# Two-layer YOCO transformer forward pass with retention, latent attention and MLPs

A Trainium2 kernel in Tile, and a series of changes to it. Each change is traced through the code, then its result is given.

The kernel is one unrolled instruction stream over 256 tokens. Weight chunks are loaded by `nc.sync.dma_start` into `raw` and split into high and low parts `wh` and `wl`, and TensorE forms each weight product from two or three matmuls into PSUM banks. `gemm_pair` multiplies 2 by 2 block matrices and replaces eight block products by seven wherever `kinds` marks an input that has a sums tile from `with_sums`. A Python queue driven by `later`, `tick` and `need` decides where in the code each follow-up step (rotation, transposes, normalisation, residual add) is written. Tile derives the semaphores from the data accesses, and each tag's fixed number of slots (14 `f2k`, 24 `act`, 2 `tp`, 4 `acc`) is handed out in the order of first writes.

## The inputs

The reference program's inputs, by name, type and shape:

~~~text
x: float32 [1, 256, 2048]
positions: int32 [1, 256]
norm_mix: float32 [2, 2048]
norm_mlp: float32 [2, 2048]
ret_w_in: float32 [1, 2048, 12288]
ret_w_out: float32 [1, 4096, 2048]
kv_norm_in: float32 [2048]
mla_w_kv_down: float32 [2048, 576]
mla_kv_norm: float32 [512]
mla_w_kv_up: float32 [512, 4096]
mla_k_nope_norm: float32 [128]
mla_k_pe_norm: float32 [64]
mla_w_dq: float32 [1, 2048, 1536]
mla_q_norm: float32 [1, 1536]
mla_w_uq: float32 [1, 1536, 3072]
mla_q_nope_norm: float32 [1, 128]
mla_q_pe_norm: float32 [1, 64]
mla_w_o: float32 [1, 2048, 2048]
mlp_w1: float32 [2, 2048, 8192]
mlp_w2: float32 [2, 8192, 2048]
~~~

## The kernel

This version passes the check below. Parts that the changes do not touch are left out, as marked.

~~~python
import itertools
import math
from contextlib import ExitStack
import numpy as np
import concourse.bass as bass
import concourse.tile as tile
from concourse import mybir
from concourse._compat import with_exitstack
F32 = mybir.dt.float32
F32R = mybir.dt.float32r
BF16 = mybir.dt.bfloat16
I32 = mybir.dt.int32
AF = mybir.ActivationFunctionType
ALU = mybir.AluOpType
AX = mybir.AxisListType
PSUM = bass.MemoryType.PSUM
class Firsts:
    def __init__(self, pairs):
        self.pairs = pairs
    def __len__(self):
        return len(self.pairs)
    def __getitem__(self, i):
        return self.pairs[i][0]
P = 128
NT = 2
S = NT * P
D = 2048
KD = D // P
NB = 4
EPS = 1e-6
RH, RDK, RDV = 8, 256, 512
NOPE, ROPE, MV, KVR, QR = 128, 64, 128, 512, 1536
KV_NBS, Q_NB = (320, 256), 384
GROUPS = (4, 4, 4, 4)
SEVEN = (3, 5, 7)
QUERY, FOUR = (3, 4, 6, 7), (3, 5, 6, 7)
PI = math.pi
G_MIX0, G_MLP0, G_KV, G_MIX1, G_MLP1 = 0, 16, 32, 48, 64
G_CKV, G_CQ, G_KN, G_QN, G_ALL = 80, 84, 96, 97, 98
C_INVR, C_INVM, C_MASK, C_ID, C_ALL = 0, 128, 160, 544, 672
MAGIC = 1.5 * 2.0**23
MAGIC_HI = 1.5 * 2.0**35
def _pi_parts():
    two_pi = 2 * PI
    c1 = round(two_pi * 2**9) / 2**9
    c2 = round((two_pi - c1) * 2**23) / 2**23
    return c1, c2, two_pi - c1 - c2
@with_exitstack
def yoco(ctx: ExitStack, tc: tile.TileContext, a):
    nc = tc.nc
    pool = ctx.enter_context(tc.tile_pool(name="sb", bufs=1))
    psum = ctx.enter_context(tc.tile_pool(name="ps", bufs=1, space=PSUM))
    def f2k(shape, name, dtype=F32):
        return pool.tile([P, *shape], dtype, tag="f2k", bufs=14, name=name)
    def small(w, name):
        return pool.tile([P, w], F32, tag="small", bufs=36, name=name)
    def shaped(t, shape):
        v = t[:, : math.prod(shape)]
        return v.rearrange("p (a b) -> p a b", a=shape[0]) if len(shape) == 2 else v
    def bank(tag, shape, name):
        t = psum.tile([P, 512], F32, tag=tag, bufs=4 if tag == "acc" else 2, name=name)
        return shaped(t, shape)
    def two_banks(name):
        return psum.tile([P, 2, 512], F32, tag="at", bufs=1, name=name)
    def act_tile(name, dtype=F32R):
        return pool.tile([P, 2, 2, S], dtype, tag="act", bufs=24, name=name)
    queue = []
    clock, count = [0], itertools.count()
    def later(n, fn):
        queue.append((clock[0] + n, next(count), fn))
    def run_first():
        i = min(range(len(queue)), key=lambda i: queue[i][:2])
        due, _, fn = queue.pop(i)
        fn()
    def tick():
        clock[0] += 1
        while queue and min(q[0] for q in queue) <= clock[0]:
            run_first()
    def need(items, n):
        while len(items) < n:
            run_first()
    gains = pool.tile([P, G_ALL], F32, name="gains")
    cst = pool.tile([P, C_ALL], F32, name="cst")
    pos_i = pool.tile([P, NT], I32, name="pos_i")
    gpe = pool.tile([P, 2 * ROPE], F32, name="gpe")
# ... lines 86 to 88 left out
    neg_half = pool.tile([P, 16], F32, name="neg_half")
# ... lines 90 to 92 left out
    dram = ctx.enter_context(tc.tile_pool(name="dr", bufs=1, space=bass.MemoryType.DRAM))
    x_home = [[dram.tile([P, 512], F32, name=f"xh_{t}_{b}") for b in range(NB)] for t in range(NT)]
    x = [[None] * NB for t in range(NT)]
    def x_tiles(name):
        def bring(b):
            both = act_tile(f"x_{name}{b}", F32)
            for t in range(NT):
                x[t][b] = both[:, t].rearrange("p i s -> p (i s)")
                nc.gpsimd.dma_start(x[t][b], x_home[t][b])
        for b in range(NB):
            later(2 * b, lambda b=b: bring(b))
    def to_home(c, p):
        for j in range(2):
            for t in range(NT):
                for part in c[t][j]:
                    nc.gpsimd.dma_start(x_home[t][2 * p + j], part, accum_op=ALU.add)
    def into_x(done, c, p):
        for j in range(2):
            later(2 * j, lambda j=j: done(2 * p + j, [c[t][j] for t in range(NT)]))
    def gain(col):
        return gains[:, col : col + 1]
    def rstd(total, n, w, name):
        m = small(w, f"{name}_m")
        nc.gpsimd.tensor_scalar(m, total, 1.0 / n, EPS, op0=ALU.mult, op1=ALU.add)
        r = small(w, f"{name}_r")
        nc.gpsimd.tensor_tensor(r, m, neg_half[:, :w], op=ALU.pow)
        return r
    def rstds(total, sizes, name):
        w = total.free_size()
        m, r = small(w, f"{name}_m"), small(w, f"{name}_r")
        view = m.rearrange("p (t i h) -> p t i h", t=NT, i=len(sizes))
        for i, n in enumerate(sizes):
            nc.vector.tensor_scalar(view[:, :, i], total[:, :, i], 1.0 / n, EPS, op0=ALU.mult, op1=ALU.add)
        nc.gpsimd.tensor_tensor(r, m, neg_half[:, :w], op=ALU.pow)
        return r.rearrange("p (t i h) -> p t i h", t=NT, i=len(sizes))
    def square_sum(src, acc, name):
        junk = pool.tile([P, 512], BF16, tag="junk", bufs=1, name=f"{name}_sq")
        nc.scalar.activation(junk[:, : src.free_size()], src, AF.Square, accum_out=acc)
    def split(h, l, src, scale=None):
        if scale is None:
            nc.scalar.copy(h, src)
            nc.vector.tensor_tensor(l, src, h.bitcast(F32), op=ALU.subtract)
        else:
            nc.scalar.activation(h, src, AF.Copy, scale=scale)
            nc.vector.scalar_tensor_tensor(
                l, src, scale, h.bitcast(F32), op0=ALU.mult, op1=ALU.subtract
            )
    def split_act(v, src, scales=(None, None)):
        if scales == (None, None):
            split(v[:, :, 0], v[:, :, 1], src)
        else:
            for j in range(2):
                split(v[:, j, 0], v[:, j, 1], src[:, j], scales[j])
    def transposed(srcs, name):
        tp = bank("tp", [2, S], name)
        for j in range(2):
            for t in range(NT):
                nc.tensor.transpose(tp[:, j, t * P : (t + 1) * P], srcs(t, j), ident)
        return tp
    def stream(w, chunk, cols, name, use, done=None, before=None):
        raw = pool.tile([P, 2048], F32, tag="raw", bufs=3, name=f"{name}_raw")
        if before is None:
            nc.sync.dma_start(raw[:, :cols], w[chunk])
        n = cols // 2
        for half in range(2):
            wh = pool.tile([P, 1024], F32R, tag="wh", bufs=5, name=f"{name}_wh{half}")
            wl = pool.tile([P, 1024], F32R, tag="wl", bufs=5, name=f"{name}_wl{half}")
            cuts = 1
            if before is not None:
                cuts = 1 if half else 2
                m = n // cuts
                for i in range(cuts):
                    lo = half * n + i * m
                    nc.sync.dma_start(raw[:, lo : lo + m], w[chunk][:, lo : lo + m])
                    if i == 0:
                        before(half)
            m = n // cuts
            for i in range(cuts):
                lo = half * n + i * m
                split(wh[:, i * m : (i + 1) * m], wl[:, i * m : (i + 1) * m], raw[:, lo : lo + m])
            use(half, wh, wl)
        if done is not None:
            queue.append((clock[0] + 1, -1, done))
        tick()
    def piece(w, chunk, acc, act, g, nk, nb, name, before=None, done=None):
        if before is None:
            need(act, 2 * g + 2)
        def use(half, wh, wl):
            for j in range(2):
                k = g * 4 + half * 2 + j
                rh, rl = (v[:, j * nb : (j + 1) * nb] for v in (wh, wl))
                for t in range(NT):
                    ah, al = (act[k // 2][:, j, i, t * P : (t + 1) * P] for i in range(2))
                    nc.tensor.matmul(acc[t], ah, rh, start=k == 0, stop=False)
                    nc.tensor.matmul(acc[t], ah, rl, start=False, stop=False)
                    nc.tensor.matmul(acc[t], al, rh, start=False, stop=k == nk - 1)
        stream(
            w, chunk, 4 * nb, f"{name}{g}", use, done and (lambda: done(acc)),
            before and (lambda half: before(2 * g + half)),
        )
    def gemm_t(w, chunk0, act, nk, name, done):
        acc = accs(512, name)
        n = nk // 8
        for g in range(n):
            need(act, 4 * g + 4)
            def use(half, wh, wl):
                for j in range(4):
                    k = g * 8 + half * 4 + j
                    a = act[k // 2][:, k % 2]
                    for f in range(2):
                        cols = slice(j * 256 + f * P, j * 256 + (f + 1) * P)
                        def low():
                            nc.tensor.matmul(acc[f][:, 0:S], wl[:, cols], a[:, 0], start=False, stop=False)
                        if k > 0:
                            low()
                        nc.tensor.matmul(
                            acc[f], wh[:, cols], a.rearrange("p i s -> p (i s)"), start=k == 0, stop=k == nk - 1
                        )
                        if k == 0:
                            low()
            stream(w, chunk0 + g, 2048, f"{name}{g}", use, (lambda: done(acc)) if g == n - 1 else None)
    def quad(w, chunk, x, mm, name):
        raw = pool.tile([P, 2048], F32, tag="raw", bufs=3, name=f"{name}_raw")
        nc.sync.dma_start(raw, w[chunk])
        v, more = x
        def a(t, k):
            return [v[:, k, i, t * P : (t + 1) * P] for i in range(2)]
        def s(n):
            return [more[:, n // 2, i, n % 2 * P : (n % 2 + 1) * P] for i in range(2)]
        def parts(src, n, part):
            wh = pool.tile([P, 1024], F32R, tag="wh", bufs=5, name=f"{name}_wh{part}")
            wl = pool.tile([P, 1024], F32R, tag="wl", bufs=5, name=f"{name}_wl{part}")
            split(wh[:, : n * 512], wl[:, : n * 512], src)
            return [[i[:, j * 512 : (j + 1) * 512] for i in (wh, wl)] for j in range(n)]
        if more is None:
            b11, b22 = parts(raw[:, 0:1024], 2, 0)
            mm("c11", a(0, 0), b11)
            mm("c21", a(1, 0), b11)
            mm("c12", a(0, 1), b22)
            mm("c22", a(1, 1), b22)
            b12, b21 = parts(raw[:, 1024:], 2, 1)
            mm("c12", a(0, 0), b12)
            mm("c22", a(1, 0), b12)
            mm("c11", a(0, 1), b21)
            mm("c21", a(1, 1), b21)
            return
        b11, b22 = parts(raw[:, 0:1024], 2, 0)
        u = [pool.tile([P, 2, 512], F32, tag="us", bufs=2, name=f"{name}_u{i}") for i in range(2)]
        nc.vector.tensor_tensor(
            u[0], raw[:, 0:1024].rearrange("p (i n) -> p i n", i=2),
            raw[:, 1024:1536].unsqueeze(1).to_broadcast([P, 2, 512]), op=ALU.add,
        )
        nc.vector.tensor_tensor(u[1][:, 0], u[0][:, 0], raw[:, 512:1024], op=ALU.add)
        nc.vector.tensor_tensor(u[1][:, 1], u[1][:, 0], raw[:, 1536:], op=ALU.add)
        mm("p1", a(0, 0), b11)
        mm("c12", s(3), b22)
        (b21,) = parts(raw[:, 1536:], 1, 1)
        mm("c11", a(0, 1), b21)
        u2, u4 = parts(u[1].rearrange("p i n -> p (i n)"), 2, 2)
        mm("c21", a(1, 1), u4)
        mm("p6", s(2), u2)
        u1, u3 = parts(u[0].rearrange("p i n -> p (i n)"), 2, 3)
        mm("p5", s(1), u1)
        mm("p7", s(0), u3)
    def gemm_pair(w, chunk0, act, kinds, name, done):
        made = {}
        total, count = {}, {}
        for seven in kinds:
            for key in ("c11", "c12", "c21"):
                total[key] = total.get(key, 0) + (1 if seven else 2)
            for key in ("p1", "p5", "p6", "p7") if seven else ("c22", "c22"):
                total[key] = total.get(key, 0) + 1
        def get(key):
            if key not in made:
                if key in ("p6", "p7"):
                    both = two_banks(f"{name}_p67")
                    made["p6"], made["p7"] = both[:, 0], both[:, 1]
                else:
                    made[key] = bank("tp" if key[0] == "p" else "acc", [512], f"{name}_{key}")
            return made[key]
        def mm(key, lhs, rhs):
            dst, n = get(key), count.get(key, 0)
            count[key] = n + 1
            (ah, al), (bh, bl) = lhs, rhs
            nc.tensor.matmul(dst, ah, bh, start=n == 0, stop=False)
            nc.tensor.matmul(dst, ah, bl, start=False, stop=False)
            nc.tensor.matmul(dst, al, bh, start=False, stop=n == total[key] - 1)
        for i in range(len(kinds)):
            need(act, i + 1)
            v, more = act[i]
            quad(w, chunk0 + i, (v, more if kinds[i] else None), mm, f"{name}{i}")
            if i == len(kinds) - 1:
                queue.append((clock[0] + 1, -1, lambda: pair_out(made, name, done)))
            tick()
    def pair_out(c, name, done):
# ... lines 288 to 294 left out
        def rest():
            nc.vector.tensor_tensor(v, o["p5"], v, op=ALU.subtract)
            nc.vector.tensor_tensor(o["p5"], o["p5"], u, op=ALU.subtract)
            done([[(o["c11"], o["p1"]), (o["c12"], v)], [(o["c21"], u), (o["c22"], o["p5"])]])
        later(1, rest)
    def summed(c):
        for row in c:
            for block in row:
                nc.vector.tensor_tensor(block[0], block[0], block[1], op=ALU.add)
        return [[block[0] for block in row] for row in c]
    def with_sums(blocks, name):
        blocks = blocks.rearrange("p j (t n) -> p (j t) n", t=NT)
        sums = f2k([4, P], f"{name}_sum")
        nc.vector.tensor_tensor(sums[:, 0:2], blocks[:, 0:2], blocks[:, 1:4:2], op=ALU.subtract)
        nc.vector.tensor_tensor(sums[:, 2], sums[:, 1], blocks[:, 0], op=ALU.subtract)
        nc.vector.tensor_tensor(sums[:, 3], blocks[:, 2], sums[:, 2], op=ALU.add)
        more = act_tile(f"{name}_more")
        split_act(more, sums.rearrange("p (j t) n -> p j (t n)", j=2))
        return more
    def accs(nb, name):
        return [bank("acc", [nb], f"{name}_acc{t}") for t in range(NT)]
    def gemm(w, chunk0, act, nk, nb, name, done, before=None):
        acc = accs(nb, name)
        n = nk // 4
        for g in range(n - 1):
            piece(w, chunk0 + g, acc, act, g, nk, nb, name, before)
        last_piece(w, chunk0, acc, act, nk, nb, name, done, before)
    def last_piece(w, chunk0, acc, act, nk, nb, name, done, before=None):
        g = nk // 4 - 1
        piece(w, chunk0 + g, acc, act, g, nk, nb, name, before, done)
    def gemm_blocks(w, chunk_of, w_pair, act, nk, name, done):
        n = nk // 4
        parts = Firsts(act)
        first = [accs(512, f"{name}{b}") for b in range(2)]
        for b in range(2):
            for g in range(n - 1):
                need(act, 2 * g + 2)
                piece(w, chunk_of(b) + g, first[b], parts, g, nk, 512, f"{name}{b}")
        for b in range(2):
            need(act, 2 * n)
            last_piece(w, chunk_of(b), first[b], parts, nk, 512, f"{name}{b}", lambda acc, b=b: done(b, acc))
        gemm_pair(w_pair, 0, act, [k in FOUR for k in range(8)], f"{name}p", lambda c: into_x(done, c, 1))
    def x_block_t(blocks, b, g0s, outs, name, sums):
        for k2 in range(2):
            tp = transposed(
                lambda t, j: blocks[t][:, (2 * k2 + j) * P : (2 * k2 + j + 1) * P], f"{name}_tp{b}{k2}"
            )
            for g0, out in zip(g0s, outs):
# ... lines 343 to 353 left out
                else:
                    split_act(v, tp, scales)
                    out.append((v, None))
    def x_rstd(ss, name):
        r = []
        for t in range(NT):
            tot = small(1, f"{name}_tot{t}")
            nc.vector.reduce_sum(tot, ss[t], axis=AX.X)
            r.append(rstd(tot, D, 1, f"{name}{t}"))
        return r
    def add_to_x(acc, b, ss, name):
        for t in range(NT):
            for part in acc[t] if isinstance(acc[t], tuple) else (acc[t],):
                nc.vector.tensor_tensor(x[t][b], part, x[t][b], op=ALU.add)
            if ss is not None:
                square_sum(x[t][b], ss[t][:, b : b + 1], f"{name}_{t}{b}")
    def into_next(ss, g0s, outs, r, name, sums=()):
        def done(b, acc):
            add_to_x(acc, b, ss, name)
            blocks = [x[t][b] for t in range(NT)]
            for t in range(NT):
                nc.gpsimd.dma_start(x_home[t][b], blocks[t])
            later(1, lambda: x_block_t(blocks, b, g0s, outs, name, sums))
            if b == NB - 1:
                r.extend(x_rstd(ss, name))
        return done
    c1, c2, c3 = _pi_parts()
    pos_f = pool.tile([P, NT], F32, name="pos_f")
    def sincos(inv, w, name):
        n = NT * w
        def f2k(shape, name):
            return shaped(act_tile(name, F32).rearrange("p j i s -> p (j i s)"), shape)
# ... lines 386 to 399 left out
        part = f2k([2, n], f"{name}_part")
        def less(dst, src, kk, c):
            nc.gpsimd.tensor_scalar(part, kk, c, None, op0=ALU.mult)
            nc.gpsimd.tensor_tensor(dst, src, part, op=ALU.subtract)
# ... lines 404 to 413 left out
        def finish(zero):
            sc = f2k([2, n], f"{name}_sc")
            nc.scalar.activation(sc, r, AF.Sin, bias=zero)
            return sc.rearrange("p i (t w) -> p i t w", t=NT)
        return finish
    scale = (NOPE + ROPE) ** -0.5
    rope_tab = pool.tile([P, 2, S], F32, name="rope_tab")
    pe_tabs = [[pool.tile([P, 2, ROPE], F32, name=f"petab{t}{i}") for i in range(2)] for t in range(NT)]
    gqn = pool.tile([P, 1], F32, name="gqn")
    def mla_tables():
        sm = mla_sc[0](no_turn[0])
        for t in range(NT):
            for i, s in ((0, 1.0), (1, scale)):
                tab = pe_tabs[t][i]
                g = gpe[:, i * ROPE : (i + 1) * ROPE]
                for half in range(2):
                    cols = slice(half * 32, half * 32 + 32)
                    other = slice(32 - half * 32, 64 - half * 32)
                    nc.vector.scalar_tensor_tensor(
                        tab[:, 0, cols], sm[:, 1, t], s, g[:, cols], op0=ALU.mult, op1=ALU.mult
                    )
                    nc.vector.scalar_tensor_tensor(
                        tab[:, 1, cols], sm[:, 0, t], s * (2 * half - 1), g[:, other], op0=ALU.mult, op1=ALU.mult
                    )
    def ret_tables():
        nc.vector.tensor_copy(pos_f, pos_i)
        ret_sc.append(sincos(cst[:, C_INVR : C_INVR + 128], 128, "tr"))
    def scale_tables():
        r0.extend(x_rstd(ss0, "n0"))
        zero = small(1, "no_turn")
        nc.gpsimd.tensor_scalar(zero, r0[1], 0.0, None, op0=ALU.mult)
        no_turn.append(zero)
        sc = ret_sc[0](zero)
        scaled = f2k([2, NT, P], "tr_scaled")
        for t in range(NT):
            nc.vector.tensor_scalar(scaled[:, :, t], sc[:, :, t], r0[t], None, op0=ALU.mult)
        def turn():
            nc.scalar.copy(rope_tab, transposed(lambda t, j: scaled[:, j, t], "tr_tp"))
        later(2, turn)
    act0, sums0, r0, ret_sc, mla_sc, no_turn = [], [], [], [], [], []
    def first_inputs(c):
        t = f2k([2, S], f"x0t_{c}")
        nc.sync.dma_start(t, a["xt"][:, 2 * c : 2 * c + 2, :])
        v = act_tile(f"a0_{c}")
        split_act(v, t, [gain(G_MIX0 + 2 * c + j) for j in range(2)])
        act0.append(v)
        sums0.append(None)
        if c in FOUR:
            def sum_up():
                again = f2k([2, S], f"x0s_{c}")
                nc.sync.dma_start(again, a["xt"][:, 2 * c : 2 * c + 2, :])
                for j in range(2):
                    nc.scalar.activation(again[:, j], again[:, j], AF.Copy, scale=gain(G_MIX0 + 2 * c + j))
                sums0[c] = with_sums(again, f"a0s_{c}")
            later(9 + c, sum_up)
    ss0 = [small(NB, f"ss0_{t}") for t in range(NT)]
    def x_in(t, b):
        return a["x"][t * P : (t + 1) * P, b * 512 : (b + 1) * 512]
    def load_x(b):
        for t in range(NT):
            x0 = f2k([512], f"x0_{t}{b}")
            nc.sync.dma_start(x0, x_in(t, b))
            square_sum(x0, ss0[t][:, b : b + 1], f"n0_{t}{b}")
            nc.gpsimd.dma_start(x_home[t][b], x0)
    def start(half):
        first_inputs(half)
# ... lines 480 to 485 left out
        if half == 7:
            for b in range(NB):
                later(2 + b, lambda b=b: load_x(b))
            later(6, scale_tables)
            later(12, lambda: mla_sc.append(sincos(cst[:, C_INVM : C_INVM + 32], 32, "tm")))
            later(20, mla_tables)
    def ret_rope(acc, out, name, wait):
        u = f2k([2, S], f"{name}_u")
# ... lines 494 to 496 left out
        def rotate():
            q = f2k([2, S], f"{name}_q")
            v = f2k([2, S], f"{name}_v")
            cos = rope_tab[:, 1].unsqueeze(1).to_broadcast([P, 2, S])
            nc.vector.tensor_tensor(q, u, cos, op=ALU.mult)
            for i in range(2):
                nc.vector.tensor_tensor(v[:, i], u[:, 1 - i], rope_tab[:, 0], op=ALU.mult)
            nc.vector.tensor_tensor(q[:, 0], q[:, 0], v[:, 0], op=ALU.subtract)
            nc.vector.tensor_tensor(q[:, 1], q[:, 1], v[:, 1], op=ALU.add)
            out.append(q)
        later(wait, rotate)
    def ret_scores(h, qk, out):
        dec = f2k([S], f"dec{h}")
        nc.sync.dma_start(dec, a["decay"][h])
        def go():
# ... lines 512 to 517 left out
            st = f2k([3 * P], f"st{h}")
            nc.vector.tensor_tensor(st[:, 0:S], sc[:, 0:S], dec, op=ALU.mult)
            nc.vector.tensor_tensor(st[:, S:], sc[:, S:], dec[:, 0:P], op=ALU.mult)
            sh = f2k([3 * P], f"sh{h}", F32R)
            sl = f2k([3 * P], f"sl{h}", F32R)
            split(sh, sl, st)
            out.extend((sh, sl))
        return go
    def ret_out(h, s, v, gate, y_act):
# ... lines 527 to 536 left out
        for t in range(NT):
            so = small(1, f"so{h}{t}")
            square_sum(o[:, t], so, f"o{h}{t}")
            ro = rstd(so, RDV, 1, f"o{h}{t}")
            y = f2k([512], f"y{h}{t}")
            nc.vector.scalar_tensor_tensor(y, o[:, t], ro, gate[t], op0=ALU.mult, op1=ALU.mult)
            ys.append(y)
        def turn():
            for k2 in range(2):
                tp = transposed(lambda t, j: ys[t][:, (2 * k2 + j) * P : (2 * k2 + j + 1) * P], f"ytp{h}{k2}")
                yt = act_tile(f"y{h}{k2}")
                more = None
                if len(y_act) in (SEVEN if h < RH // 2 else SEVEN[1:]):
                    u = f2k([2, S], f"yu{h}{k2}")
                    nc.scalar.copy(u, tp)
                    split_act(yt, u)
                    more = with_sums(u, f"y{h}{k2}")
                else:
                    split_act(yt, tp)
                y_act.append((yt, more))
        later(2, turn)
    ss = [small(NB, f"ss1_{t}") for t in range(NT)]
    act, r = [], []
    into_n1 = into_next(ss, [G_MLP0], [act], r, "n1", SEVEN)
    halves = [[], []]
    def ret_projected(h, qk, gate, v, s):
        wait = 0 if h else 8
        def keyed(acc):
            ret_rope(acc, qk, f"rk{h}", max(wait - 4, 0))
            later(max(wait - 4, 0) + (2 if h else 1), ret_scores(h, qk, s))
        gemm_t(a["ret_w_qk"], h * 2, act0, KD, f"rq{h}", lambda acc: ret_rope(acc, qk, f"rq{h}", max(wait - 2, 0)))
        gemm_t(a["ret_w_qk"], (RH + h) * 2, act0, KD, f"rk{h}", keyed)
    def ret_valued(src, h, s, v, gate):
        for t in range(NT):
            vh = f2k([512], f"vh{h}{t}", F32R)
            vl = f2k([512], f"vl{h}{t}", F32R)
            split(vh, vl, src[t], r0[t])
            v.append((vh, vl))
        later(1, lambda: ret_out(h, s, v, gate, halves[h // 4]))
    def ret_out_half(i):
        w = a["ret_w_out"]
        if i:
            x_tiles("ro")
        for p in range(2):
            first = SEVEN[1:] if i else SEVEN
            def done(c, p=p):
                into_x(into_n1, c, p) if i else to_home(c, p)
            gemm_pair(w, p * 16 + 8 * i, halves[i], [k in first for k in range(8)], f"ro{i}{p}", done)
    for h in range(RH):
        qk, gate, v, s = [], [], [], []
        if h == 0:
            def gated(acc, gate=gate):
                src = [f2k([512], f"gate_raw{t}") for t in range(NT)]
                for t in range(NT):
                    nc.scalar.copy(src[t], acc[t])
                def silu():
                    for t in range(NT):
                        g = f2k([512], f"gate0{t}")
                        nc.scalar.activation(g, src[t], AF.Silu, scale=r0[t])
                        gate.append(g)
                later(8, silu)
            gemm(a["ret_w_gv0"], 0, act0, KD, 512, "rg0", gated, start)
            ret_projected(h, qk, gate, v, s)
            gemm(
                a["ret_w_gv0"], 4, act0, KD, 512, "rv0",
                lambda acc, v=v, s=s, gate=gate: ret_valued(acc, 0, s, v, gate),
            )
            continue
        def paired(c, h=h, gate=gate, v=v, s=s):
            for t, j in ((0, 0), (1, 0), (0, 1), (1, 1)):
                nc.gpsimd.dma_start(c[t][j][0], c[t][j][1], accum_op=ALU.add)
            def landed():
                for t in range(NT):
                    nc.scalar.activation(c[t][0][0], c[t][0][0], AF.Silu, scale=r0[t])
                    gate.append(c[t][0][0])
                ret_valued([c[t][1][0] for t in range(NT)], h, s, v, gate)
            later(1, landed)
        ret_projected(h, qk, gate, v, s)
        if h == RH // 2:
            ret_out_half(0)
        need(r0, NT)
        while None in [sums0[k] for k in FOUR]:
            run_first()
        gemm_pair(a["ret_w_gv"], (h - 1) * 8, list(zip(act0, sums0)), [k in FOUR for k in range(8)], f"rp{h}", paired)
    ret_out_half(1)
    def mlp(layer, act, r, done):
        w1, w2 = a[f"mlp_w1_{layer}"], a[f"mlp_w2_{layer}"]
        f0 = 0
        for gi, nf in enumerate(GROUPS):
            hid, blocks = [], []
            kinds = [i in SEVEN for i in range(2 * nf)]
            last = gi == len(GROUPS) - 1
            def up(c, p, hid=hid, blocks=blocks):
                need(r, NT)
                c = summed(c)
                for t in range(NT):
                    for i in range(2):
                        nc.scalar.activation(c[t][i], c[t][i], AF.Relu, scale=r[t])
                def turn(i):
                    for q in (2 * i, 2 * i + 1):
                        name = f"hid{layer}_{p}{q}"
                        tp = transposed(
                            lambda t, j: c[t][q // 2][:, (q % 2 * 2 + j) * P : (q % 2 * 2 + j + 1) * P], f"{name}_tp"
                        )
                        u = f2k([2, S], f"{name}_u")
                        nc.scalar.activation(u, tp, AF.Square)
                        v = act_tile(name)
                        split_act(v, u)
                        blocks.append((v, with_sums(u, name) if len(blocks) in SEVEN else None))
                        hid.append(v)
                later(0, lambda: turn(0))
                later(1, lambda: turn(1))
            for p in range(f0 // 2, (f0 + nf) // 2):
                seven = SEVEN if p else SEVEN[1:]
                gemm_pair(
                    w1, p * 8, act, [i in seven for i in range(8)], f"u{layer}_{p}", lambda c, p=p, up=up: up(c, p)
                )
            if last:
                x_tiles(f"mlp{layer}")
            for p in range(2):
                if last and p:
                    for b in (2, 3):
                        need(hid, 2 * nf)
                        gemm(
                            a[f"mlp_w2t_{layer}"], (b - 2) * nf, hid, 4 * nf, 512, f"d{layer}_{gi}{b}",
                            lambda acc, b=b: done(b, acc),
                        )
                    continue
                def add(c, p=p, last=last):
                    into_x(done, c, p) if last else to_home(c, p)
                gemm_pair(w2, p * 32 + 2 * f0, blocks, kinds, f"d{layer}_{gi}{p}", add)
            f0 += nf
    ss = [small(NB, f"ss2_{t}") for t in range(NT)]
    act_kv, act_q, r2 = [], [], []
    mlp(0, act, r, into_next(ss, [G_KV, G_MIX1], [act_kv, act_q], r2, "n2", QUERY))
    need(r2, 2)
    def pe_rope(dst, u, src, t, i, heads):
        def tab(j, lo, n):
            return pe_tabs[t][i][:, j, lo : lo + n].unsqueeze(1).to_broadcast([P, heads, n])
        nc.vector.tensor_tensor(dst, src, tab(0, 0, 64), op=ALU.mult)
        nc.vector.tensor_tensor(u[:, :, 0:32], src[:, :, 32:64], tab(1, 0, 32), op=ALU.mult)
        nc.vector.tensor_tensor(u[:, :, 32:64], src[:, :, 0:32], tab(1, 32, 32), op=ALU.mult)
        nc.vector.tensor_tensor(dst, dst, u, op=ALU.add)
    down = [[], []]
    sck = [small(2, f"sck{t}") for t in range(NT)]
    rc, ckv = [], []
    kpe_t = pool.tile([P, 2, S], F32R, name="kpe_t")
    def downed(acc, b):
        for t in range(NT):
            d = f2k([KV_NBS[b]], f"down{t}{b}")
            nc.scalar.activation(d, acc[t], AF.Copy, scale=r2[t])
            down[t].append(d)
            square_sum(d[:, 0:S], sck[t][:, b : b + 1], f"ck{t}{b}")
# ... lines 690 to 692 left out
        for t in range(NT):
# ... lines 694 to 696 left out
            spe = small(1, f"spe{t}")
            raw = down[t][0][:, S:]
            square_sum(raw, spe, f"kpe{t}")
            rp = rstd(spe, ROPE, 1, f"kpe{t}")
            kp = f2k([2, 2, ROPE], f"kp{t}")
# ... lines 702 to 709 left out
        def turn():
            tp = transposed(lambda t, j: kps[t][:, j].rearrange("p h c -> p (h c)"), "kpe_tp")
            nc.scalar.copy(kpe_t, tp)
            for k2 in range(2):
                tp = transposed(lambda t, j: down[t][k2][:, j * P : (j + 1) * P], f"ckvtp{k2}")
                v = act_tile(f"ckv{k2}")
                split_act(v, tp, [gain(G_CKV + 2 * k2 + j) for j in range(2)])
                ckv.append(v)
# ... lines 718 to 733 left out
        def turn():
            for k2 in range(2):
                tp = transposed(lambda t, j: cqb[t][:, (2 * k2 + j) * P : (2 * k2 + j + 1) * P], f"cqtp{b}{k2}")
                v = act_tile(f"cq{b}{k2}")
                split_act(v, tp, [gain(G_CQ + b * 4 + 2 * k2 + j) for j in range(2)])
                cq.append(v)
        later(1, turn)
    def queried_pair(c):
        c = summed(c)
        for j in range(2):
            queried([c[t][j] for t in range(NT)], j)
# ... lines 745 to 768 left out
        def turn():
            tp = transposed(lambda t, j: kr[t][:, 1, j], f"kntp{b}")
            kt = act_tile(f"kt{b}")
            split(kt[:, 0], kt[:, 1], tp, gain(G_KN))
            k_t.append(kt)
# ... lines 774 to 806 left out
        def turn():
            tp = transposed(lambda t, j: qr[t][0][:, j, 0:NOPE], f"qntp{b}")
            raw = f2k([2, S], f"qt{b}")
            nc.scalar.activation(raw, tp, AF.Copy, scale=gqn)
            qt = [f2k([2, S], f"qt{b}{i}", F32R) for i in range(2)]
            split(qt[0], qt[1], raw)
            tp = transposed(lambda t, j: qr[t][1][:, j].rearrange("p i c -> p (i c)"), f"qptp{b}")
            qpe = f2k([2, S], f"qpe{b}", F32R)
            nc.scalar.copy(qpe, tp)
            later(3, lambda: score(b, qt, qpe))
        later(3, turn)
    def score(b, qt, qpe):
# ... lines 819 to 852 left out
        def turn():
            pt = []
            for hh in range(2):
                tp = bank("tp", [3 * P], f"ptp{b}{hh}")
                for i, src in enumerate((p[0][:, hh], p[1][:, hh, 0:P], p[1][:, hh, P:])):
                    nc.tensor.transpose(tp[:, i * P : (i + 1) * P], src, ident)
                o = f2k([3 * P], f"pt{b}{hh}")
                nc.scalar.copy(o, tp)
                pt.append(o)
            later(2, lambda: values(b, pt))
        later(3, turn)
    def values(b, pt):
        o = bank("tp", [2, S], f"ao{b}")
# ... lines 866 to 868 left out
        v = act_tile(f"ot{b}")
        if b in FOUR:
            u = f2k([2, S], f"ou{b}")
            nc.scalar.copy(u, o)
            split_act(v, u)
            o_act.append((v, with_sums(u, f"ot{b}")))
        else:
            split_act(v, o)
            o_act.append((v, None))
    for b in range(8):
        gemm(a["mla_w_uq"], b * 3, cq, 12, Q_NB, f"uq{b}", lambda acc, b=b: query(acc, b))
    ss = [small(NB, f"ss3_{t}") for t in range(NT)]
    act, r = [], []
    x_tiles("wo")
    gemm_blocks(
        a["mla_w_o"], lambda b: b * 4, a["mla_w_op"], o_act, KD, "wo", into_next(ss, [G_MLP1], [act], r, "n3", SEVEN)
    )
    def finish(b, acc):
        add_to_x(acc, b, None, "")
        for t in range(NT):
            nc.sync.dma_start(a["out"][t * P : (t + 1) * P, b * 512 : (b + 1) * 512], x[t][b])
    mlp(1, act, r, finish)
    while queue:
        run_first()
def _chunks(w, nb, kb=4):
    k, n = w.shape
    w = w.reshape(k // (kb * P), kb, P, n // nb, nb).transpose(3, 0, 2, 1, 4)
    return np.ascontiguousarray(w).reshape(-1, P, kb * nb)
def _quads(w):
    k, n = w.shape
    w = w.reshape(k // 256, 2, P, n // 1024, 2, 512).transpose(3, 0, 2, 1, 4, 5)
    w = np.stack([w[:, :, :, 0, 0], w[:, :, :, 1, 1], w[:, :, :, 0, 1], w[:, :, :, 1, 0]], axis=3)
    return np.ascontiguousarray(w).reshape(-1, P, 2048)
def _constants():
# ... lines 903 to 913 left out
    cst[:, C_ID : C_ID + P] = np.eye(P)
    lg = np.log1p(-np.exp2(-5.0 - np.arange(RH, dtype=np.float64)))
    diff = np.arange(S)[None, :] - i[:, None]
    dec = np.where(diff >= 0, np.exp(np.maximum(diff, 0) * lg[:, None, None]), 0.0) * RDK**-0.5
    return cst, dec.astype(f)
def kernel(**inputs):
# ... lines 920 to 923 left out
    def cols(v):
        return v.reshape(-1, P).T
# ... lines 926 to 934 left out
    gv = np.stack(
        [w_in[:, -RH * RDV :].reshape(D, RH, RDV), w_in[:, 2 * RH * RDK : -RH * RDV].reshape(D, RH, RDV)], axis=2
    )
    arrays = {
        "x": x,
        "xt": x.T.reshape(KD, P, S).transpose(1, 0, 2),
        "pos": g["positions"].reshape(NT, P).T,
        "gains": gains,
        "gpe": np.broadcast_to(gpe, (P, 2 * ROPE)),
        "cst": cst,
        "decay": dec,
        "ret_w_qk": _chunks(w_in[:, : 2 * RH * RDK], RDK, 8),
        "ret_w_gv0": _chunks(gv[:, 0].reshape(D, 2 * RDV), RDV),
        "ret_w_gv": _quads(gv[:, 1:].reshape(D, (RH - 1) * 2 * RDV)),
        "ret_w_out": _quads(g["ret_w_out"][0]),
        "mla_w_kv_up": _chunks(g["mla_w_kv_up"], 512),
        "mla_w_dq": _chunks(g["mla_w_dq"][0], 512),
        "mla_w_dqp": _quads(g["mla_w_dq"][0][:, :1024]),
        "mla_w_uq": _chunks(g["mla_w_uq"][0], Q_NB),
        "mla_w_o": _chunks(g["mla_w_o"][0][:, :1024], 512),
        "mla_w_op": _quads(g["mla_w_o"][0][:, 1024:]),
    }
    down = g["mla_w_kv_down"]
    arrays["mla_w_kv_down_0"] = _chunks(np.concatenate([down[:, :256], down[:, 512:]], axis=1), KV_NBS[0])
    arrays["mla_w_kv_down_1"] = _chunks(down[:, 256:512], KV_NBS[1])
    for i in range(2):
        arrays[f"mlp_w1_{i}"] = _quads(g["mlp_w1"][i])
        arrays[f"mlp_w2_{i}"] = _quads(g["mlp_w2"][i])
        arrays[f"mlp_w2t_{i}"] = _chunks(g["mlp_w2"][i][-512 * GROUPS[-1] :, 1024:], 512)
    arrays = {n: np.ascontiguousarray(v) for n, v in arrays.items()}
    nc = bacc.Bacc("TRN2", target_bir_lowering=False, num_devices=1)
    aps = {
        n: nc.dram_tensor(f"in_{n}", v.shape, mybir.dt.from_np(v.dtype), kind="ExternalInput").ap()
        for n, v in arrays.items()
    }
    aps["out"] = nc.dram_tensor("out_0", (S, D), F32, kind="ExternalOutput").ap()
    with tile.TileContext(nc) as tc:
        yoco(tc, aps)
    r = run_bass_kernel_spmd(nc, [{f"in_{n}": v for n, v in arrays.items()}], core_ids=[0])
    return r.results[0]["out_0"].reshape(1, S, D)
~~~

## The check

Each version is built for the chip and then run in the instruction-level simulator with its race detector on. The run must end, and the outputs must be finite and agree with the reference within bounds. A version can fail by a data race (a PSUM bank conflict among them), a semaphore race, a deadlock, NaN or inf, wrong values, a read of memory that it has not written, or a refusal by the build. The simulator fills memory that was never written with NaN and refuses most reads of bytes that still belong to an earlier tile. Tile gives a tile its slot at its first write; tiles of one tag take their slots in the order in which the code first writes them, while other ready work may be reordered; a deadlock over slots is found when the kernel is built.

## Change 1, to the kernel above

~~~diff
--- before.py
+++ after.py
@@ -603,14 +603,11 @@
             )
             continue
         def paired(c, h=h, gate=gate, v=v, s=s):
-            for t, j in ((0, 0), (1, 0), (0, 1), (1, 1)):
-                nc.gpsimd.dma_start(c[t][j][0], c[t][j][1], accum_op=ALU.add)
-            def landed():
-                for t in range(NT):
-                    nc.scalar.activation(c[t][0][0], c[t][0][0], AF.Silu, scale=r0[t])
-                    gate.append(c[t][0][0])
-                ret_valued([c[t][1][0] for t in range(NT)], h, s, v, gate)
-            later(1, landed)
+            c = summed(c)
+            for t in range(NT):
+                nc.scalar.activation(c[t][0], c[t][0], AF.Silu, scale=r0[t])
+                gate.append(c[t][0])
+            ret_valued([c[t][1] for t in range(NT)], h, s, v, gate)
         ret_projected(h, qk, gate, v, s)
         if h == RH // 2:
             ret_out_half(0)
~~~

The change replaces the accumulating DMAs in `paired` with the vector adds of `summed`, and runs the Silu and `ret_valued` at once rather than one tick later. Two things are to be checked: whether `s` and `gate` of each head are filled before `ret_out` reads them, and whether the 14 `f2k` slots suffice for the blocks, `vh` and `vl` in the new order of first writes.

For heads 1 to 7, `keyed` queues the scores two ticks ahead. `gemm_pair` then ticks eight times before `pair_out`, and once more before `rest` calls `paired`, so `s` holds `sh` and `sl`. Inside `paired` both `gate.append` calls precede `ret_valued`, which only queues `ret_out` with `later(1, ...)`. Head 0 keeps its path: `silu` is due at clock 12, the scores at 13, queued at clock 8, and `ret_out` at 13, queued at 12. `run_first` pops by due time, then count, so both lists are full at each read.

When `rest` calls `paired`, `sh`, `sl` and the eight blocks hold 10 `f2k` slots. The four adds of `summed` touch only these blocks, wait for no new tile, and free the four second members. Two `vh` and two `vl` bring the count back to 10 of 14, and each split then frees one `c[t][1]`, leaving 8 held as the next head goes on. The holders that wait for `vh` and `vl`, written after them, find slots free for these, and the adds form the sums the DMAs formed.

Verdict: it passes the check.

Result: the version passed the check.

## Change 2, on top of change 1

~~~diff
--- before.py
+++ after.py
@@ -131,12 +131,11 @@
     def split(h, l, src, scale=None):
         if scale is None:
             nc.scalar.copy(h, src)
-            nc.vector.tensor_tensor(l, src, h.bitcast(F32), op=ALU.subtract)
-        else:
-            nc.scalar.activation(h, src, AF.Copy, scale=scale)
-            nc.vector.scalar_tensor_tensor(
-                l, src, scale, h.bitcast(F32), op0=ALU.mult, op1=ALU.subtract
-            )
+            return nc.vector.tensor_tensor(l, src, h.bitcast(F32), op=ALU.subtract)
+        nc.scalar.activation(h, src, AF.Copy, scale=scale)
+        return nc.vector.scalar_tensor_tensor(
+            l, src, scale, h.bitcast(F32), op0=ALU.mult, op1=ALU.subtract
+        )
     def split_act(v, src, scales=(None, None)):
         if scales == (None, None):
             split(v[:, :, 0], v[:, :, 1], src)
@@ -211,6 +210,11 @@
                         if k == 0:
                             low()
             stream(w, chunk0 + g, 2048, f"{name}{g}", use, (lambda: done(acc)) if g == n - 1 else None)
+    def queued_behind(ins, before):
+        tc.add_manual_dep(
+            ins.ins, before.ins.name,
+            mybir.DependencyInfo(mybir.DependencyClass.NoSync, mybir.DependencyReason.DATA), reason="order",
+        )
     def quad(w, chunk, x, mm, name):
         raw = pool.tile([P, 2048], F32, tag="raw", bufs=3, name=f"{name}_raw")
         nc.sync.dma_start(raw, w[chunk])
@@ -219,10 +223,12 @@
             return [v[:, k, i, t * P : (t + 1) * P] for i in range(2)]
         def s(n):
             return [more[:, n // 2, i, n % 2 * P : (n % 2 + 1) * P] for i in range(2)]
-        def parts(src, n, part):
+        def parts(src, n, part, after=None):
             wh = pool.tile([P, 1024], F32R, tag="wh", bufs=5, name=f"{name}_wh{part}")
             wl = pool.tile([P, 1024], F32R, tag="wl", bufs=5, name=f"{name}_wl{part}")
-            split(wh[:, : n * 512], wl[:, : n * 512], src)
+            low = split(wh[:, : n * 512], wl[:, : n * 512], src)
+            if after is not None:
+                queued_behind(low, after)
             return [[i[:, j * 512 : (j + 1) * 512] for i in (wh, wl)] for j in range(n)]
         if more is None:
             b11, b22 = parts(raw[:, 0:1024], 2, 0)
@@ -243,10 +249,11 @@
             raw[:, 1024:1536].unsqueeze(1).to_broadcast([P, 2, 512]), op=ALU.add,
         )
         nc.vector.tensor_tensor(u[1][:, 0], u[0][:, 0], raw[:, 512:1024], op=ALU.add)
-        nc.vector.tensor_tensor(u[1][:, 1], u[1][:, 0], raw[:, 1536:], op=ALU.add)
+        summed_up = nc.vector.tensor_tensor(u[1][:, 1], u[1][:, 0], raw[:, 1536:], op=ALU.add)
+        b11, b22 = parts(raw[:, 0:1024], 2, 0, summed_up)
         mm("p1", a(0, 0), b11)
         mm("c12", s(3), b22)
-        (b21,) = parts(raw[:, 1536:], 1, 1)
+        (b21,) = parts(raw[:, 1536:], 1, 1, summed_up)
         mm("c11", a(0, 1), b21)
         u2, u4 = parts(u[1].rearrange("p i n -> p (i n)"), 2, 2)
         mm("c21", a(1, 1), u4)
@@ -621,7 +628,7 @@
         f0 = 0
         for gi, nf in enumerate(GROUPS):
             hid, blocks = [], []
-            kinds = [i in SEVEN for i in range(2 * nf)]
+            kinds = [i in FOUR for i in range(2 * nf)]
             last = gi == len(GROUPS) - 1
             def up(c, p, hid=hid, blocks=blocks):
                 need(r, NT)
@@ -639,7 +646,7 @@
                         nc.scalar.activation(u, tp, AF.Square)
                         v = act_tile(name)
                         split_act(v, u)
-                        blocks.append((v, with_sums(u, name) if len(blocks) in SEVEN else None))
+                        blocks.append((v, with_sums(u, name) if len(blocks) in FOUR else None))
                         hid.append(v)
                 later(0, lambda: turn(0))
                 later(1, lambda: turn(1))
~~~

The change adds a `parts` call for `b11` and `b22`, orders two low-part subtractions against `summed_up` by manual edges, and uses `FOUR` for the MLP's down products. Two things are to be checked: whether those edges form no cycle with the slots of `wh`, `wl`, `raw` and `us`, and whether the 24 `act` slots hold the additional sums tile per group.

`summed_up` reads `u[1][:, 0]` and `raw[:, 1536:]` and writes `u[1]`; it touches no `wh` or `wl`. Both subtractions that `queued_behind` places behind it stand after it in `quad`, on the same engine, so the edges run with the code. Its two `us` slots come from the preceding seven-product quad, whose last splits are earlier still. A seven-product quad now first writes five `wh` and five `wl`, but the first pair has no matmul reader and frees after its own split. With five slots each, later pairs wait only for matmuls and splits already written, and no cycle forms.

`n1` and `n3` use `SEVEN`, so `act` holds 8 inputs and 3 sums. A group adds 8 `hid` tiles and sums at 3, 5, 6 and 7: 23 of 24. `FOUR` also sets `kinds`, so marked quads find their sums. The next group's tiles follow both down products, which read the old ones. When `x_tiles` runs in the last group, `act` has been read already, and 12 tiles plus 4 `x` tiles make 16; the next inputs are written after the first down product, the last reader of the sums tiles.

Verdict: it passes the check.

Result: the version passed the check.

## Change 3, on top of change 2

~~~diff
--- before.py
+++ after.py
@@ -32,7 +32,7 @@
 NOPE, ROPE, MV, KVR, QR = 128, 64, 128, 512, 1536
 KV_NBS, Q_NB = (320, 256), 384
 GROUPS = (4, 4, 4, 4)
-SEVEN = (3, 5, 7)
+SEVEN, LATE, ODD, HEAD = (3, 5, 7), (5, 7), (3, 5, 6, 7), (3, 5, 6, 7)
 QUERY, FOUR = (3, 4, 6, 7), (3, 5, 6, 7)
 PI = math.pi
 G_MIX0, G_MLP0, G_KV, G_MIX1, G_MLP1 = 0, 16, 32, 48, 64
@@ -242,7 +242,6 @@
             mm("c11", a(0, 1), b21)
             mm("c21", a(1, 1), b21)
             return
-        b11, b22 = parts(raw[:, 0:1024], 2, 0)
         u = [pool.tile([P, 2, 512], F32, tag="us", bufs=2, name=f"{name}_u{i}") for i in range(2)]
         nc.vector.tensor_tensor(
             u[0], raw[:, 0:1024].rearrange("p (i n) -> p i n", i=2),
@@ -465,7 +464,7 @@
         split_act(v, t, [gain(G_MIX0 + 2 * c + j) for j in range(2)])
         act0.append(v)
         sums0.append(None)
-        if c in FOUR:
+        if c in HEAD:
             def sum_up():
                 again = f2k([2, S], f"x0s_{c}")
                 nc.sync.dma_start(again, a["xt"][:, 2 * c : 2 * c + 2, :])
@@ -553,7 +552,7 @@
                 tp = transposed(lambda t, j: ys[t][:, (2 * k2 + j) * P : (2 * k2 + j + 1) * P], f"ytp{h}{k2}")
                 yt = act_tile(f"y{h}{k2}")
                 more = None
-                if len(y_act) in (SEVEN if h < RH // 2 else SEVEN[1:]):
+                if len(y_act) in (HEAD if h < RH // 2 else ODD):
                     u = f2k([2, S], f"yu{h}{k2}")
                     nc.scalar.copy(u, tp)
                     split_act(yt, u)
@@ -564,7 +563,7 @@
         later(2, turn)
     ss = [small(NB, f"ss1_{t}") for t in range(NT)]
     act, r = [], []
-    into_n1 = into_next(ss, [G_MLP0], [act], r, "n1", SEVEN)
+    into_n1 = into_next(ss, [G_MLP0], [act], r, "n1", ODD)
     halves = [[], []]
     def ret_projected(h, qk, gate, v, s):
         wait = 0 if h else 8
@@ -585,7 +584,7 @@
         if i:
             x_tiles("ro")
         for p in range(2):
-            first = SEVEN[1:] if i else SEVEN
+            first = (ODD if p else LATE) if i else HEAD
             def done(c, p=p):
                 into_x(into_n1, c, p) if i else to_home(c, p)
             gemm_pair(w, p * 16 + 8 * i, halves[i], [k in first for k in range(8)], f"ro{i}{p}", done)
@@ -619,16 +618,15 @@
         if h == RH // 2:
             ret_out_half(0)
         need(r0, NT)
-        while None in [sums0[k] for k in FOUR]:
+        while None in [sums0[k] for k in HEAD]:
             run_first()
-        gemm_pair(a["ret_w_gv"], (h - 1) * 8, list(zip(act0, sums0)), [k in FOUR for k in range(8)], f"rp{h}", paired)
+        gemm_pair(a["ret_w_gv"], (h - 1) * 8, list(zip(act0, sums0)), [k in HEAD for k in range(8)], f"rp{h}", paired)
     ret_out_half(1)
     def mlp(layer, act, r, done):
         w1, w2 = a[f"mlp_w1_{layer}"], a[f"mlp_w2_{layer}"]
         f0 = 0
         for gi, nf in enumerate(GROUPS):
             hid, blocks = [], []
-            kinds = [i in FOUR for i in range(2 * nf)]
             last = gi == len(GROUPS) - 1
             def up(c, p, hid=hid, blocks=blocks):
                 need(r, NT)
@@ -646,19 +644,19 @@
                         nc.scalar.activation(u, tp, AF.Square)
                         v = act_tile(name)
                         split_act(v, u)
-                        blocks.append((v, with_sums(u, name) if len(blocks) in FOUR else None))
+                        blocks.append((v, with_sums(u, name) if len(blocks) in ODD else None))
                         hid.append(v)
                 later(0, lambda: turn(0))
                 later(1, lambda: turn(1))
             for p in range(f0 // 2, (f0 + nf) // 2):
-                seven = SEVEN if p else SEVEN[1:]
+                seven = SEVEN if p % 2 else ODD if p else LATE
                 gemm_pair(
                     w1, p * 8, act, [i in seven for i in range(8)], f"u{layer}_{p}", lambda c, p=p, up=up: up(c, p)
                 )
             if last:
                 x_tiles(f"mlp{layer}")
             for p in range(2):
-                if last and p:
+                if last and p and layer:
                     for b in (2, 3):
                         need(hid, 2 * nf)
                         gemm(
@@ -668,6 +666,7 @@
                     continue
                 def add(c, p=p, last=last):
                     into_x(done, c, p) if last else to_home(c, p)
+                kinds = [i in (ODD if p else SEVEN) for i in range(2 * nf)]
                 gemm_pair(w2, p * 32 + 2 * f0, blocks, kinds, f"d{layer}_{gi}{p}", add)
             f0 += nf
     ss = [small(NB, f"ss2_{t}") for t in range(NT)]
@@ -885,7 +884,7 @@
     act, r = [], []
     x_tiles("wo")
     gemm_blocks(
-        a["mla_w_o"], lambda b: b * 4, a["mla_w_op"], o_act, KD, "wo", into_next(ss, [G_MLP1], [act], r, "n3", SEVEN)
+        a["mla_w_o"], lambda b: b * 4, a["mla_w_op"], o_act, KD, "wo", into_next(ss, [G_MLP1], [act], r, "n3", ODD)
     )
     def finish(b, acc):
         add_to_x(acc, b, None, "")
@@ -964,7 +963,7 @@
     for i in range(2):
         arrays[f"mlp_w1_{i}"] = _quads(g["mlp_w1"][i])
         arrays[f"mlp_w2_{i}"] = _quads(g["mlp_w2"][i])
-        arrays[f"mlp_w2t_{i}"] = _chunks(g["mlp_w2"][i][-512 * GROUPS[-1] :, 1024:], 512)
+    arrays["mlp_w2t_1"] = _chunks(g["mlp_w2"][1][-512 * GROUPS[-1] :, 1024:], 512)
     arrays = {n: np.ascontiguousarray(v) for n, v in arrays.items()}
     nc = bacc.Bacc("TRN2", target_bir_lowering=False, num_devices=1)
     aps = {
~~~

The change drops the first `parts` call in `quad`, reassigns the seven-product indices through `LATE`, `ODD` and `HEAD`, and finishes layer 0 with `gemm_pair`. Two things are to be checked: whether every index marked in `kinds` or `first` has a sums tile in its input list, and whether the 24 `act` slots cover `blocks`, the `x` tiles and the next inputs during that last product.

`halves[0]` has sums at `HEAD` and is read with `HEAD`. `halves[1]`, `act` and `blocks` have them at `ODD`, which contains `SEVEN` and `LATE`, so none is missing. In layer 0's last product, after quad 3, 7 block and sums tiles, 3 `x` tiles and at most 10 inputs make 20 of 24 `act` slots.

What decides is `tp`, two slots, in `ret_out_half(1)`. Let `pair_out` for `p` = 0 run at tick C. `rest` follows at C + 1, and `x_block_t` for blocks 0 and 1 at C + 2 and C + 4. For `p` = 1, `ODD` marks quad 3, issued before tick C + 4, so `p1` and `p5` take both slots ahead of block 1's transposes. Only `pair_out`, after quad 7, drains them, into `f2k` blocks. In `f2k` order these come behind the sums of input 3, made from block 1's second transpose. That transpose waits for `p1` and `p5`, so the circle closes and all four `acc` banks stay held. Layer 0's last product repeats the pattern, but lies behind this one.

Verdict: it deadlocks.

Result: the version deadlocked.

~~~text
DeadlockException: Deadlock detected!
Tile n1_tp10_6421 (needed by I-6422, InstMatmult from kernel.py::149) is waiting for a slot of tag 'tp' of pool 'ps' (bufs=2); all of that tag's slots are held by ro11_p1_6385, ro11_p5_6414.
Tile u0_0_c11_6639 (needed by I-6640, InstMatmult from kernel.py::283) is waiting for a slot of tag 'acc' of pool 'ps' (bufs=4); all of that tag's slots are held by ro11_c11_6232, ro11_c12_6240, ro11_c21_6236, ro11_c22_6244.
Tile u0_02_wh1_6763 (needed by I-6765, InstTensorCopy from kernel.py::133) is waiting for a slot of tag 'wh' of pool 'sb' (bufs=5); all of that tag's slots are held by u0_00_wh0_6635, u0_00_wh1_6655, u0_01_wh0_6685, u0_01_wh1_6701, u0_02_wh0_6747.
[cut]
~~~

## Change 4, on top of change 2

~~~diff
--- before.py
+++ after.py
@@ -32,7 +32,7 @@
 NOPE, ROPE, MV, KVR, QR = 128, 64, 128, 512, 1536
 KV_NBS, Q_NB = (320, 256), 384
 GROUPS = (4, 4, 4, 4)
-SEVEN = (3, 5, 7)
+SEVEN, LATE, ODD, HEAD = (3, 5, 7), (5, 7), (1, 3, 5, 7), (2, 4, 6, 7)
 QUERY, FOUR = (3, 4, 6, 7), (3, 5, 6, 7)
 PI = math.pi
 G_MIX0, G_MLP0, G_KV, G_MIX1, G_MLP1 = 0, 16, 32, 48, 64
@@ -242,7 +242,6 @@
             mm("c11", a(0, 1), b21)
             mm("c21", a(1, 1), b21)
             return
-        b11, b22 = parts(raw[:, 0:1024], 2, 0)
         u = [pool.tile([P, 2, 512], F32, tag="us", bufs=2, name=f"{name}_u{i}") for i in range(2)]
         nc.vector.tensor_tensor(
             u[0], raw[:, 0:1024].rearrange("p (i n) -> p i n", i=2),
@@ -465,7 +464,7 @@
         split_act(v, t, [gain(G_MIX0 + 2 * c + j) for j in range(2)])
         act0.append(v)
         sums0.append(None)
-        if c in FOUR:
+        if c in HEAD:
             def sum_up():
                 again = f2k([2, S], f"x0s_{c}")
                 nc.sync.dma_start(again, a["xt"][:, 2 * c : 2 * c + 2, :])
@@ -553,7 +552,7 @@
                 tp = transposed(lambda t, j: ys[t][:, (2 * k2 + j) * P : (2 * k2 + j + 1) * P], f"ytp{h}{k2}")
                 yt = act_tile(f"y{h}{k2}")
                 more = None
-                if len(y_act) in (SEVEN if h < RH // 2 else SEVEN[1:]):
+                if len(y_act) in (HEAD if h < RH // 2 else LATE):
                     u = f2k([2, S], f"yu{h}{k2}")
                     nc.scalar.copy(u, tp)
                     split_act(yt, u)
@@ -564,7 +563,7 @@
         later(2, turn)
     ss = [small(NB, f"ss1_{t}") for t in range(NT)]
     act, r = [], []
-    into_n1 = into_next(ss, [G_MLP0], [act], r, "n1", SEVEN)
+    into_n1 = into_next(ss, [G_MLP0], [act], r, "n1", ODD)
     halves = [[], []]
     def ret_projected(h, qk, gate, v, s):
         wait = 0 if h else 8
@@ -585,7 +584,7 @@
         if i:
             x_tiles("ro")
         for p in range(2):
-            first = SEVEN[1:] if i else SEVEN
+            first = (ODD if p else LATE) if i else HEAD
             def done(c, p=p):
                 into_x(into_n1, c, p) if i else to_home(c, p)
             gemm_pair(w, p * 16 + 8 * i, halves[i], [k in first for k in range(8)], f"ro{i}{p}", done)
@@ -619,16 +618,15 @@
         if h == RH // 2:
             ret_out_half(0)
         need(r0, NT)
-        while None in [sums0[k] for k in FOUR]:
+        while None in [sums0[k] for k in HEAD]:
             run_first()
-        gemm_pair(a["ret_w_gv"], (h - 1) * 8, list(zip(act0, sums0)), [k in FOUR for k in range(8)], f"rp{h}", paired)
+        gemm_pair(a["ret_w_gv"], (h - 1) * 8, list(zip(act0, sums0)), [k in HEAD for k in range(8)], f"rp{h}", paired)
     ret_out_half(1)
     def mlp(layer, act, r, done):
         w1, w2 = a[f"mlp_w1_{layer}"], a[f"mlp_w2_{layer}"]
         f0 = 0
         for gi, nf in enumerate(GROUPS):
             hid, blocks = [], []
-            kinds = [i in FOUR for i in range(2 * nf)]
             last = gi == len(GROUPS) - 1
             def up(c, p, hid=hid, blocks=blocks):
                 need(r, NT)
@@ -646,19 +644,19 @@
                         nc.scalar.activation(u, tp, AF.Square)
                         v = act_tile(name)
                         split_act(v, u)
-                        blocks.append((v, with_sums(u, name) if len(blocks) in FOUR else None))
+                        blocks.append((v, with_sums(u, name) if len(blocks) in ODD else None))
                         hid.append(v)
                 later(0, lambda: turn(0))
                 later(1, lambda: turn(1))
             for p in range(f0 // 2, (f0 + nf) // 2):
-                seven = SEVEN if p else SEVEN[1:]
+                seven = SEVEN if p % 2 else ODD if p else LATE
                 gemm_pair(
                     w1, p * 8, act, [i in seven for i in range(8)], f"u{layer}_{p}", lambda c, p=p, up=up: up(c, p)
                 )
             if last:
                 x_tiles(f"mlp{layer}")
             for p in range(2):
-                if last and p:
+                if last and p and layer:
                     for b in (2, 3):
                         need(hid, 2 * nf)
                         gemm(
@@ -668,6 +666,7 @@
                     continue
                 def add(c, p=p, last=last):
                     into_x(done, c, p) if last else to_home(c, p)
+                kinds = [i in (ODD if p else SEVEN) for i in range(2 * nf)]
                 gemm_pair(w2, p * 32 + 2 * f0, blocks, kinds, f"d{layer}_{gi}{p}", add)
             f0 += nf
     ss = [small(NB, f"ss2_{t}") for t in range(NT)]
@@ -885,7 +884,7 @@
     act, r = [], []
     x_tiles("wo")
     gemm_blocks(
-        a["mla_w_o"], lambda b: b * 4, a["mla_w_op"], o_act, KD, "wo", into_next(ss, [G_MLP1], [act], r, "n3", SEVEN)
+        a["mla_w_o"], lambda b: b * 4, a["mla_w_op"], o_act, KD, "wo", into_next(ss, [G_MLP1], [act], r, "n3", ODD)
     )
     def finish(b, acc):
         add_to_x(acc, b, None, "")
@@ -964,7 +963,7 @@
     for i in range(2):
         arrays[f"mlp_w1_{i}"] = _quads(g["mlp_w1"][i])
         arrays[f"mlp_w2_{i}"] = _quads(g["mlp_w2"][i])
-        arrays[f"mlp_w2t_{i}"] = _chunks(g["mlp_w2"][i][-512 * GROUPS[-1] :, 1024:], 512)
+    arrays["mlp_w2t_1"] = _chunks(g["mlp_w2"][1][-512 * GROUPS[-1] :, 1024:], 512)
     arrays = {n: np.ascontiguousarray(v) for n, v in arrays.items()}
     nc = bacc.Bacc("TRN2", target_bir_lowering=False, num_devices=1)
     aps = {
~~~

The change drops the first `parts` call in `quad`, spreads seven-product indices through new `LATE`, `ODD` and `HEAD` sets, and ends layer 0 with `gemm_pair`. Two things are to be checked: whether the 24 `act` slots are released in time for each first write, and whether the products `gemm_pair` counts in `total` match those `quad` issues for `act0`, `halves`, `act` and `blocks`.

`act` and one MLP group hold 12 + 12 of 24 `act` slots. In layer 0's last product, after quad 1, 9 block and sums tiles, 4 `x` tiles and 4 inputs make 17, so `act` suffices.

`halves[1]` has sums only at `LATE`, yet `first` for `p` = 1 is `ODD`. Quads 1 and 3 get `None` and issue eight products: `c22` receives 12, while `total` says 8, so `stop` comes early. The Trainium skill's page "PSUM — Partial Sum Buffer" gives `last_mm` no effect on the chip. Slots are settled earlier, when the kernel is built.

There, layer 0's last product marks quad 1, and `p1` and `p5` take both `tp` slots. With the preceding `pair_out` at tick C, block 0's transposes come at C + 2, after quad 1, and wait. Block 1's transposes queue behind them, and so do the `f2k` sums of input 3, which is in `QUERY`. The `f2k` blocks of `pair_out`, which would drain `p1` and `p5`, are written after those sums. The circle closes.

Verdict: it deadlocks.

Result: the version deadlocked.

~~~text
DeadlockException: Deadlock detected!
Tile n2_tp00_12299 (needed by I-12300, InstMatmult from kernel.py::149) is waiting for a slot of tag 'tp' of pool 'ps' (bufs=2); all of that tag's slots are held by d0_31_p1_12263, d0_31_p5_12292.
Tile kd02_wh1_12836 (needed by I-12838, InstTensorCopy from kernel.py::133) is waiting for a slot of tag 'wh' of pool 'sb' (bufs=5); all of that tag's slots are held by kd00_wh0_12706, kd00_wh1_12722, kd01_wh0_12786, kd01_wh1_12802, kd02_wh0_12820.
Tile kd11_raw_12930 (needed by I-12931, InstDMACopy from kernel.py::154) is waiting for a slot of tag 'raw' of pool 'sb' (bufs=3); all of that tag's slots are held by kd02_raw_12818, kd03_raw_12852, kd10_raw_12896.
If the tiles on a line above must be live at the same time, raise bufs= for their tag or give some of them another tag.
[cut]
~~~

## Change 5, on top of change 2

~~~diff
--- before.py
+++ after.py
@@ -32,7 +32,7 @@
 NOPE, ROPE, MV, KVR, QR = 128, 64, 128, 512, 1536
 KV_NBS, Q_NB = (320, 256), 384
 GROUPS = (4, 4, 4, 4)
-SEVEN = (3, 5, 7)
+SEVEN, LATE, ODD, HEAD = (3, 5, 7), (5, 7), (1, 3, 5, 7), (2, 4, 6, 7)
 QUERY, FOUR = (3, 4, 6, 7), (3, 5, 6, 7)
 PI = math.pi
 G_MIX0, G_MLP0, G_KV, G_MIX1, G_MLP1 = 0, 16, 32, 48, 64
@@ -249,11 +249,10 @@
             raw[:, 1024:1536].unsqueeze(1).to_broadcast([P, 2, 512]), op=ALU.add,
         )
         nc.vector.tensor_tensor(u[1][:, 0], u[0][:, 0], raw[:, 512:1024], op=ALU.add)
-        summed_up = nc.vector.tensor_tensor(u[1][:, 1], u[1][:, 0], raw[:, 1536:], op=ALU.add)
-        b11, b22 = parts(raw[:, 0:1024], 2, 0, summed_up)
+        nc.vector.tensor_tensor(u[1][:, 1], u[1][:, 0], raw[:, 1536:], op=ALU.add)
         mm("p1", a(0, 0), b11)
         mm("c12", s(3), b22)
-        (b21,) = parts(raw[:, 1536:], 1, 1, summed_up)
+        (b21,) = parts(raw[:, 1536:], 1, 1)
         mm("c11", a(0, 1), b21)
         u2, u4 = parts(u[1].rearrange("p i n -> p (i n)"), 2, 2)
         mm("c21", a(1, 1), u4)
@@ -465,7 +464,7 @@
         split_act(v, t, [gain(G_MIX0 + 2 * c + j) for j in range(2)])
         act0.append(v)
         sums0.append(None)
-        if c in FOUR:
+        if c in HEAD:
             def sum_up():
                 again = f2k([2, S], f"x0s_{c}")
                 nc.sync.dma_start(again, a["xt"][:, 2 * c : 2 * c + 2, :])
@@ -553,7 +552,7 @@
                 tp = transposed(lambda t, j: ys[t][:, (2 * k2 + j) * P : (2 * k2 + j + 1) * P], f"ytp{h}{k2}")
                 yt = act_tile(f"y{h}{k2}")
                 more = None
-                if len(y_act) in (SEVEN if h < RH // 2 else SEVEN[1:]):
+                if len(y_act) in (HEAD if h < RH // 2 else LATE):
                     u = f2k([2, S], f"yu{h}{k2}")
                     nc.scalar.copy(u, tp)
                     split_act(yt, u)
@@ -564,7 +563,7 @@
         later(2, turn)
     ss = [small(NB, f"ss1_{t}") for t in range(NT)]
     act, r = [], []
-    into_n1 = into_next(ss, [G_MLP0], [act], r, "n1", SEVEN)
+    into_n1 = into_next(ss, [G_MLP0], [act], r, "n1", ODD)
     halves = [[], []]
     def ret_projected(h, qk, gate, v, s):
         wait = 0 if h else 8
@@ -585,7 +584,7 @@
         if i:
             x_tiles("ro")
         for p in range(2):
-            first = SEVEN[1:] if i else SEVEN
+            first = LATE if i else HEAD
             def done(c, p=p):
                 into_x(into_n1, c, p) if i else to_home(c, p)
             gemm_pair(w, p * 16 + 8 * i, halves[i], [k in first for k in range(8)], f"ro{i}{p}", done)
@@ -619,16 +618,15 @@
         if h == RH // 2:
             ret_out_half(0)
         need(r0, NT)
-        while None in [sums0[k] for k in FOUR]:
+        while None in [sums0[k] for k in HEAD]:
             run_first()
-        gemm_pair(a["ret_w_gv"], (h - 1) * 8, list(zip(act0, sums0)), [k in FOUR for k in range(8)], f"rp{h}", paired)
+        gemm_pair(a["ret_w_gv"], (h - 1) * 8, list(zip(act0, sums0)), [k in HEAD for k in range(8)], f"rp{h}", paired)
     ret_out_half(1)
     def mlp(layer, act, r, done):
         w1, w2 = a[f"mlp_w1_{layer}"], a[f"mlp_w2_{layer}"]
         f0 = 0
         for gi, nf in enumerate(GROUPS):
             hid, blocks = [], []
-            kinds = [i in FOUR for i in range(2 * nf)]
             last = gi == len(GROUPS) - 1
             def up(c, p, hid=hid, blocks=blocks):
                 need(r, NT)
@@ -646,19 +644,19 @@
                         nc.scalar.activation(u, tp, AF.Square)
                         v = act_tile(name)
                         split_act(v, u)
-                        blocks.append((v, with_sums(u, name) if len(blocks) in FOUR else None))
+                        blocks.append((v, with_sums(u, name) if len(blocks) in ODD else None))
                         hid.append(v)
                 later(0, lambda: turn(0))
                 later(1, lambda: turn(1))
             for p in range(f0 // 2, (f0 + nf) // 2):
-                seven = SEVEN if p else SEVEN[1:]
+                seven = SEVEN if p % 2 else ODD if p else LATE
                 gemm_pair(
                     w1, p * 8, act, [i in seven for i in range(8)], f"u{layer}_{p}", lambda c, p=p, up=up: up(c, p)
                 )
             if last:
                 x_tiles(f"mlp{layer}")
             for p in range(2):
-                if last and p:
+                if last and p and layer:
                     for b in (2, 3):
                         need(hid, 2 * nf)
                         gemm(
@@ -668,6 +666,7 @@
                     continue
                 def add(c, p=p, last=last):
                     into_x(done, c, p) if last else to_home(c, p)
+                kinds = [i in ((LATE if last else ODD) if p else SEVEN) for i in range(2 * nf)]
                 gemm_pair(w2, p * 32 + 2 * f0, blocks, kinds, f"d{layer}_{gi}{p}", add)
             f0 += nf
     ss = [small(NB, f"ss2_{t}") for t in range(NT)]
@@ -885,7 +884,7 @@
     act, r = [], []
     x_tiles("wo")
     gemm_blocks(
-        a["mla_w_o"], lambda b: b * 4, a["mla_w_op"], o_act, KD, "wo", into_next(ss, [G_MLP1], [act], r, "n3", SEVEN)
+        a["mla_w_o"], lambda b: b * 4, a["mla_w_op"], o_act, KD, "wo", into_next(ss, [G_MLP1], [act], r, "n3", ODD)
     )
     def finish(b, acc):
         add_to_x(acc, b, None, "")
@@ -964,7 +963,7 @@
     for i in range(2):
         arrays[f"mlp_w1_{i}"] = _quads(g["mlp_w1"][i])
         arrays[f"mlp_w2_{i}"] = _quads(g["mlp_w2"][i])
-        arrays[f"mlp_w2t_{i}"] = _chunks(g["mlp_w2"][i][-512 * GROUPS[-1] :, 1024:], 512)
+    arrays["mlp_w2t_1"] = _chunks(g["mlp_w2"][1][-512 * GROUPS[-1] :, 1024:], 512)
     arrays = {n: np.ascontiguousarray(v) for n, v in arrays.items()}
     nc = bacc.Bacc("TRN2", target_bir_lowering=False, num_devices=1)
     aps = {
~~~

The change keeps only the first `b11`, `b22` split without manual edges, reassigns seven-product indices through `LATE`, `ODD` and `HEAD`, and ends layer 0 with `gemm_pair`. Two things are to be checked: whether each index marked for `gemm_pair` has a sums tile in `act0`, `halves`, `act` or `blocks`, and whether the 24 `act` slots free up in the order of first writes.

`act0` and `halves[0]` have sums at (2, 4, 6, 7), and both products use `HEAD`. `halves[1]` has them at (5, 7), and its `first` is `LATE`. `act` and `blocks` have them at (1, 3, 5, 7), which contains `SEVEN`, `ODD` and `LATE`. So `more` is a tile in every marked quad, and `total` matches the products issued.

`act0` and `halves[0]` hold 12 + 12 `act` slots, and `ret_out_half(0)` reads the latter before head 4 adds tiles. `act` and one MLP group hold 12 + 12, and the next group's tiles follow both down products. In layer 0's last product, after quad 3, 6 block and sums tiles, 3 `x` tiles and at most 10 inputs make 19.

That product also shares the two `tp` slots with `x_block_t`. With the preceding `pair_out` at tick C, `x_block_t` runs at C + 2 and C + 4. `LATE` first writes `p1` and `p5` in quad 5, after tick C + 5, so the transposes come first and free their slots. Every product that uses `ODD` follows one that ends in `to_home`, which makes no transposes. In the heads, `HEAD` first marks quad 2, which comes after the two ticks at which `keyed` has the scores due, so the scores are written first.

Verdict: it passes the check.

Result: the version passed the check.
